# A change to a kernel

A Trainium2 kernel in raw Bass. Each change is traced through the code before it is run; then its result is given, and at the end why.

## The inputs

From the reference program:

~~~python
D_MODEL = 1024
BATCH = 1
SEQ = 1024
DEPTH = 1
DEC_BATCH = 8
DEC_SEQ = 1
PAST_LEN = 8192
PAGE_SIZE = 128
POOL_WIDTH = D_MODEL // 2
POOL_WINDOWS = (2, 4, 8, 16)
N_POOL_GROUPS = len(POOL_WINDOWS)
POOL_GROUP_DIM = POOL_WIDTH // N_POOL_GROUPS
POOL_STATE_LEN = max(POOL_WINDOWS) - 1
N_HEADS = 8
QK_NOPE_DIM = 64
QK_ROPE_DIM = 32
QK_HEAD_DIM = QK_NOPE_DIM + QK_ROPE_DIM
V_HEAD_DIM = 64
MLA_WIDTH = N_HEADS * V_HEAD_DIM
Q_LORA_RANK = 384
KV_LORA_RANK = 256
MIX_WIDTH = POOL_WIDTH + MLA_WIDTH
IN_WIDTH = POOL_WIDTH + Q_LORA_RANK + KV_LORA_RANK + QK_ROPE_DIM
D_FF = 2816
CONV_WIDTH = 3
CONV_STATE_LEN = CONV_WIDTH - 1
ROPE_BASE = 10000.0
RMS_EPS = 1e-6
Q_BLOCK = 128
kernel_name = "hymba_pool_mla_convffn_step"
~~~

The reference program's inputs, by name, type and shape:

~~~text
x_prompt: float32 [1, 1024, 1024]
x_sample: float32 [8, 1, 1024]
cache_ckv: float32 [1, 640, 128, 256]
cache_kpe: float32 [1, 640, 128, 32]
state_pool: float32 [1, 8, 15, 512]
state_conv: float32 [1, 8, 2, 2816]
page_table: int32 [8, 64]
g_mix: float32 [1, 1024]
w_in: float32 [1, 1024, 1184]
g_q_a: float32 [1, 384]
w_uq: float32 [1, 384, 768]
g_qn: float32 [1, 80]
g_kv_a: float32 [1, 256]
w_uk: float32 [1, 256, 8, 64]
g_kn: float32 [1, 80]
w_uv: float32 [1, 256, 8, 64]
w_pool: float32 [1, 4, 128, 128]
s_pool: float32 [1, 512]
g_out: float32 [1, 1024]
w_o: float32 [1, 1024, 1024]
g_ffn: float32 [1, 1024]
w_gate: float32 [1, 1024, 2816]
w_up: float32 [1, 1024, 2816]
conv_w: float32 [1, 3, 2816]
conv_b: float32 [1, 2816]
w_down: float32 [1, 2816, 1024]
~~~

## The kernel

This version passes the check below. Parts that the changes do not touch are left out, as marked.

~~~python
from contextlib import ExitStack
import math
import numpy as np
import concourse.bass as bass
from concourse import mybir
F32 = mybir.dt.float32
F32R = mybir.dt.float32r
I32 = mybir.dt.int32
ALU = mybir.AluOpType
ACT = mybir.ActivationFunctionType
AX = mybir.AxisListType
P = 128
# ... lines 13 to 15 left out
NB = 8
PAST = 8192
# ... lines 18 to 24 left out
NH, DN, DR, DV = 8, 64, 32, 64
DH = DN + DR
# ... lines 27 to 82 left out
def inputs_and_heads(nc, io, keep):
# ... lines 84 to 87 left out
    with ExitStack() as stack:
# ... lines 89 to 124 left out
        keep.counts = c.at("counts", [P, 4, 16], F32, free_raw + 4480)
# ... lines 126 to 148 left out
        keep.projected, keep.u_out, keep.kpe_out, keep.state_kept = projected, u_out, kpe_out, state_kept
        keep.u_kept, keep.q_kept, keep.kv_kept, keep.w_kv_in = u_kept, q_kept, kv_kept, w_kv_in
        keep.q_turned, keep.kv_turned, keep.stored_kv = q_turned, kv_turned, stored_kv
        keep.roped, keep.w_lo_done, keep.pages_in = roped, w_lo_done, pages_in
# ... lines 153 to 212 left out
        def _(act):
# ... lines 214 to 222 left out
            def hi(n):
                for half in range(2):
# ... lines 225 to 227 left out
                    nc.scalar.activation(hT_hi[:, n % 2, 4 * half:4 * half + 4, :],
                                         tr[:, half, :].rearrange("p (c t) -> p c t", t=P),
                                         ACT.Copy).then_inc(hi_done, 1)
            def latents(n):
# ... lines 232 to 242 left out
                nc.scalar.activation(u_nat[:, b, :], out[:, b, 0, 0:PW], ACT.Copy).then_inc(u_out, 1)
# ... lines 244 to 246 left out
            def kept_u(n):
                i, bu = ORDER[n], POST[n][0]
                act.wait_ge(u_turned, n + 1)
                if i < PT:
                    nc.scalar.activation(keep.uT[:, :, HIST + i * P:HIST + (i + 1) * P],
                                         tr[:, bu, :].rearrange("p (g t) -> p g t", t=P), ACT.Copy).then_inc(u_kept, 1)
                else:
                    nc.scalar.activation(keep.usT[:, :, :, HIST],
                                         tr[:, bu, :].rearrange("p (g t) -> p g t", t=P)[:, :, 0:NB],
                                         ACT.Copy).then_inc(u_kept, 1)
            def kept_latents(n):
# ... lines 258 to 260 left out
                nc.scalar.activation(keep.cqT[:, :, cols], tr[:, bq, 0:RQ].rearrange("p (g t) -> p g t", t=P),
                                     ACT.Copy).then_inc(q_kept, 1)
                act.wait_ge(kv_turned, n + 1)
                nc.scalar.activation(keep.ckvT[:, :, cols], tr[:, bk, 0:RK].rearrange("p (g t) -> p g t", t=P),
                                     ACT.Copy).then_inc(kv_kept, 1)
            def keep_state():
                act.wait_ge(state_turned, 1)
                nc.scalar.activation(keep.usT[:, :, :, 0:HIST],
                                     tr[:, 1, :].rearrange("p (g n) -> p g n", n=P)[:, :, 0:NB * HIST]
                                     .rearrange("p g (b r) -> p g b r", r=HIST), ACT.Copy).then_inc(state_kept, 1)
# ... lines 271 to 275 left out
            for k in range(DC):
                act.wait_ge(w_in[k % WB], 16 * (k // WB + 1))
                nc.scalar.activation(w_hi[:, k, :], w_raw[k % WB], ACT.Copy, scale=g_mix[:, k:k + 1]).then_inc(w_hi_done, 1)
# ... lines 279 to 511 left out
class Heads:
    HALF = 512
    def __init__(self, nc, io, keep, c, tr, out):
        self.nc, self.io, self.keep, self.T, self.out = nc, io, keep, tr, out
# ... lines 516 to 535 left out
        self.sq_k = place("sq_k", [P, NH * DN])
# ... lines 537 to 549 left out
        self.u_hi = [c.at(f"{n}_hi", [P, RK // P, NH * DN], F32R, half + 8 * D * i) for i, n in enumerate(("uk", "uv"))]
        self.u_lo = [c.at(f"{n}_lo", [P, RK // P, NH * DN], F32R, half + 8 * D * i + 4 * D) for i, n in enumerate(("uk", "uv"))]
# ... lines 552 to 566 left out
        keep.mask_in = c.sem("mask_in")
# ... lines 568 to 580 left out
    def sync(self, sp):
        nc, io, keep, consts = self.nc, self.io, self.keep, self.consts
        col = lambda ap, a, n: ap[0, a:a + n].rearrange("(p o) -> p o", o=1)
        sp.wait_ge(keep.projected, NT)
        with nc.allow_non_contiguous_dma(reason="gains as columns, a few hundred values"):
            for j, name in enumerate(("g_qn", "g_kn")):
                sp.dma_start(self.g_col[0:DN + HR, j:j + 1], col(io[name], 0, DN + HR)).then_inc(consts, 16)
                sp.dma_start(self.g_col[DN + HR:DH, j:j + 1], col(io[name], DN, HR)).then_inc(consts, 16)
            sp.dma_start(self.s_pool[:], io["s_pool"][0].rearrange("(g p) -> p g", p=P)).then_inc(consts, 16)
        sp.dma_start(self.w_pool[:], io["w_pool"][0].rearrange("g c d -> c g d")).then_inc(consts, 16)
        for j, name in enumerate(("g_qn", "g_kn")):
            sp.dma_start(self.g_row[:, j, 0:DN + HR], row_broadcast(io[name], DN + HR)).then_inc(consts, 16)
        sp.dma_start(keep.causal[:], io["causal"]).then_inc(keep.mask_in, 16)
    def project(self, pe, i, between=None):
        nc, keep, w_uk, w_uq = self.nc, self.keep, self.keep.w_uk, self.w_uq
# ... lines 596 to 638 left out
        nc, keep, T, number, units = self.nc, self.keep, self.T, self.number, self.units
# ... lines 640 to 690 left out
    def weights_hi(self, act, keep_last_u):
        nc, keep, G = self.nc, self.keep, 4 * DH
        act.wait_ge(keep.w_kv_in, 32)
        act.wait_ge(keep.projected, NT)
        nc.scalar.activation(self.u_hi[0][:], self.u_raw[0][:], ACT.Copy).then_inc(self.w_halved, 1)
# ... lines 696 to 698 left out
        for k in range(RQ // P):
            for g in range(2):
                nc.scalar.activation(self.uq_hi[2 * k + g], self.w_uq[:, k, g * G:(g + 1) * G], ACT.Copy)\
                  .then_inc(self.w_halved, 1)
    def latents_hi(self, act, i):
# ... lines 704 to 708 left out
        self.nc.scalar.activation(self.lat_hi[i % 2][:], self.lat[:, :, i * P:(i + 1) * P], ACT.Copy)\
          .then_inc(self.lat_hi_done, 1)
    def scalar(self, act, keep_last_u, keep_last_latents):
        nc, keep, T, number = self.nc, self.keep, self.T, self.number
        sq_q, sq_k, sq_e, kpe_ss, s_pool = self.sq_q, self.sq_k, self.sq_e, self.kpe_ss, self.s_pool
        step = Steps(act, self.act_step)
# ... lines 715 to 732 left out
        def keep_units(i, us):
            for u in us:
# ... lines 735 to 740 left out
                if u == 0:
                    nc.scalar.activation(keep.v[:, i, :], t[:, :], ACT.Copy).then_inc(self.unit_out, 1)
                elif u < 3:
                    nc.scalar.activation(keep.kT[:, hs, cols], heads, ACT.Copy).then_inc(self.unit_out, 1)
                else:
                    if i == 0 and u == 3:
                        act.wait_ge(self.gains, 1)
                    nc.scalar.activation(keep.qT[:, hs, cols], heads, ACT.Copy,
# ... lines 749 to 751 left out
        nc.scalar.activation(self.u_hi[1][:], self.u_raw[1][:], ACT.Copy).then_inc(self.w_halved, 1)
# ... lines 753 to 768 left out
        def keep_pooled(g, j):
            n = number["y", g, j]
            act.wait_ge(self.units, n + 1)
            nc.scalar.activation(keep.mixT[:, g, j * self.HALF:(j + 1) * self.HALF], T[:, n % 2, 0:self.HALF], ACT.Copy,
# ... lines 773 to 778 left out
        for g in range(4):
            last = nc.scalar.activation(keep.mixT[:, g, SEQ:TOK], T[:, n % 2, g * NB:(g + 1) * NB], ACT.Copy,
# ... lines 781 to 800 left out
    def vector(self, dve):
        nc, keep = self.nc, self.keep
# ... lines 803 to 805 left out
        step = Steps(dve, self.dve_step)
        def constants():
# ... lines 808 to 812 left out
            step(nc.vector.tensor_copy(g_row[:, :, DN + HR:DH], g_row[:, :, DN:DN + HR]))
# ... lines 814 to 819 left out
        def sums(i):
            dve.wait_ge(self.squared, i + 1)
            step(nc.vector.tensor_reduce(ss[:, 0, :], sq_q[:].rearrange("p (h d) -> p h d", d=DH), AX.X, ALU.add))
            step(nc.vector.tensor_reduce(ss[:, 1, :], sq_k[:].rearrange("p (h d) -> p h d", d=DN), AX.X, ALU.add))
# ... lines 824 to 826 left out
        def scale_heads(i):
# ... lines 828 to 839 left out
            rq = rs[:, 0:NH].unsqueeze(2).to_broadcast([P, NH, DH])
            rk = rs[:, NH:2 * NH].unsqueeze(2)
# ... lines 842 to 846 left out
            nc.vector.tensor_tensor(k_nat[:, b, :, 0:DN], K.rearrange("p (h d) -> p h d", d=DN),
                                    rk.to_broadcast([P, NH, DN]), ALU.mult)
            nc.vector.tensor_tensor(k_nat[:, b, :, DN:DH], keep.kpe[:, i:i + 1, :].to_broadcast([P, NH, DR]),
                                    rk.to_broadcast([P, NH, DR]), ALU.mult).then_inc(self.k_ready, 1)
# ... lines 851 to 877 left out
        step(nc.vector.tensor_tensor(keep.q_s[:], q_nat[0:NB, b], g_row[0:NB, 0:1, :].to_broadcast([NB, NH, DH]),
# ... lines 879 to 881 left out
    def gpsimd(self, pool):
        nc, keep, q_nat, rot = self.nc, self.keep, self.q_nat, self.rot
        step = Steps(pool, self.pool_step)
        def rotate(i):
            pool.wait_ge(self.q_scaled, i + 1)
            a, b_ = q_nat[:, i % 2, :, DN:DN + HR], q_nat[:, i % 2, :, DN + HR:DH]
            cos = keep.cos[:, i:i + 1, :].to_broadcast([P, NH, HR])
            sin = keep.sin[:, i:i + 1, :].to_broadcast([P, NH, HR])
# ... lines 890 to 899 left out
def attend_prompt(nc, io, keep):
    with ExitStack() as stack:
# ... lines 902 to 908 left out
        S = c.ps("S", [P, 2, SEQ])
        T = c.ps("T", [P, 2, 512])
        O = c.ps("O", [P, 2, 512])
        scored, masked, maxed, exped, normed = (c.sem(n) for n in ("scored", "masked", "maxed", "exped", "normed"))
# ... lines 913 to 922 left out
        w_ukT = [c.at(f"w_ukT{n}", [DN, NH, P], F32, keep.dead + 4 * D + 8 * D * n) for n in range(2)]
        mirrorT = c.at("mirrorT", [DN, NH, NB], F32, keep.dead + 40 * D)
# ... lines 925 to 947 left out
        def _(pool):
# ... lines 949 to 954 left out
            pool.dma_start(keep.q_dram.rearrange("b (h d) -> b h d", h=NH), keep.q_s[:, :, DN:DH]).then_inc(q_stored, 16)
            step(nc.gpsimd.memset(keep.s_new[:], MASKED))
            step(nc.gpsimd.tensor_scalar(off, keep.own[:], 1.0, -MASKED, ALU.subtract, ALU.mult))
            step(nc.gpsimd.tensor_tensor(mine, keep.own[:], keep.s_own[:].unsqueeze(1).to_broadcast([NB, NB, NH]),
# ... lines 959 to 975 left out
            nc.gpsimd.tensor_tensor(keep.w_row, keep.v_row, stat[BETA].unsqueeze(2).to_broadcast([NB, NH, DN]), ALU.mult)\
# ... lines 977 to 981 left out
            pool.dma_start(keep.w_mirror, row_broadcast(keep.w_dram[0:1, :], NH * DN)).then_inc(row_in, 16)
            pool.dma_start(keep.coef[:].rearrange("p b h -> p (b h)"), row_broadcast(keep.coef_dram, NB * NH))\
# ... lines 984 to 986 left out
            for ck in range(2):
                nc.gpsimd.tensor_tensor(keep.fresh[:, 0, ck, :].rearrange("p (h d) -> p h d", h=NH),
                                        keep.w_mirror.rearrange("p (h d) -> p h d", h=NH),
                                        keep.u[:, ck, 0, :].unsqueeze(2).to_broadcast([P, NH, DN]), ALU.mult)\
# ... lines 991 to 1001 left out
        def _(pe):
            def score(n):
# ... lines 1004 to 1011 left out
                last.then_inc(scored, 1)
            def prepare(u):
# ... lines 1014 to 1016 left out
                if what == "w":
                    for j in range(4):
                        h, ck = divmod(4 * k + j, 2)
                        last = nc.tensor.transpose(t[0:DN, j * P:(j + 1) * P], keep.w_uk[:, ck, h * DN:(h + 1) * DN],
                                                   keep.ident[:])
                elif what == "q":
                    pe.wait_ge(arm_made, 1)
                    for h in range(NH):
                        last = nc.tensor.transpose(t[0:DN, h * NB:(h + 1) * NB], keep.v_row[:, h, :],
# ... lines 1026 to 1068 left out
        def _(dve):
            step = Steps(dve, reflect_step)
            def reflect():
                q = keep.q_s[:, :, 0:DN]
# ... lines 1073 to 1077 left out
                step(nc.vector.tensor_tensor(keep.v_row, q, ge.unsqueeze(2).to_broadcast([NB, NH, DN]), ALU.mult))
# ... lines 1079 to 1082 left out
            def peak(n):
                _, i, _ = items[n]
                dve.wait_ge(scored, n + 1)
# ... lines 1086 to 1113 left out
        def _(act):
# ... lines 1115 to 1122 left out
            def keep_p(n):
                if n % 2 == 0 and n >= 4:
                    act.wait_ge(mixed, n // 2 - 1)
                for u in range(first_unit[n], end_unit[n]):
                    act.wait_ge(turned, u + 1)
                    dst, src = keep_unit(u)
                    nc.scalar.activation(dst, src, ACT.Copy).then_inc(kept, 1)
            def keep_out(s):
                hp, i, _ = items[2 * s]
                act.wait_ge(mixed, s + 1)
                nc.scalar.activation(keep.mixT[:, 4 + hp, i * P:(i + 1) * P], O[:, s % 2, 0:P], ACT.Copy)\
# ... lines 1134 to 1144 left out
            def keep_prepared(u):
# ... lines 1146 to 1148 left out
                if what == "w":
                    for ck in range(2):
                        last = nc.scalar.activation(w_ukT[ck][:, 2 * k:2 * k + 2, :],
                                                    t[0:DN].rearrange("p (a c k) -> p a c k", a=2, c=2)[:, :, ck, :], ACT.Copy)
                elif what == "q":
                    last = nc.scalar.activation(mirrorT[:].rearrange("p h b -> p (h b)"), t[0:DN, 0:NH * NB], ACT.Copy)
                else:
                    last = nc.scalar.activation(keep.u[:], t[:, 0:2 * NH * NB].rearrange("p (c h b) -> p c b h", c=2, h=NH),
                                                ACT.Copy)
                last.then_inc(kept, 1)
            def split_w(ck):
                act.wait_ge(w_made, ck + 1)
                nc.scalar.activation(keep.w_hi[:, 0, ck, :], keep.fresh[:, 0, ck, :], ACT.Copy).then_inc(w_hi_set, 1)
# ... lines 1162 to 1180 left out
TILES = PAST // P
PAIRS = TILES // 2
WIDE = NH * DN
RING = CHUNKS * 3 // 2
RAWS = (TILES + 1) * NH
CELLS = RAWS + 2 * TILES * NH + TILES
# ... lines 1187 to 1196 left out
    par = b % 2
# ... lines 1198 to 1207 left out
def cache_and_merge(nc, io, keep):
    START, PACE = 36, 7
    with ExitStack() as stack:
# ... lines 1211 to 1217 left out
        probs = c.at("probs", [P, TILES + 1, NH], F32, near + 32 * D)
        assert near + 32 * D + 4 * (TILES + 1) * NH <= wide
# ... lines 1220 to 1242 left out
        cut = [0, RAWS, RAWS + TILES * NH, RAWS + 2 * TILES * NH, CELLS]
        raw, rot, ss = (cells[:, :, cut[n]:cut[n + 1]].rearrange("p a (t h) -> p a t h", h=NH) for n in range(3))
# ... lines 1245 to 1250 left out
        head_rows = after("head_rows", [P, TILES, NH])
# ... lines 1252 to 1274 left out
        KS = banks[:, 0:4, :].rearrange("p (t a) n -> p t a n", a=2)
        KK, SQ = KS[:, :, 0, :], KS[:, :, 1, :]
# ... lines 1277 to 1287 left out
        keyed, squared, summed, scored = c.sem("keyed"), c.sem("squared"), c.sem("summed"), c.sem("scored")
# ... lines 1289 to 1322 left out
        keep.half_done, keep.h_lo_done, keep.x1_half, keep.x1_stored = half_done, h_lo_done, x1_half, stored
        keep.tiles_stored = [16 * len(range(n, NT, XS)) for n in range(XS)]
# ... lines 1325 to 1328 left out
        def _(sp):
# ... lines 1330 to 1357 left out
            sp.wait_ge(summed, NB * TILES)
# ... lines 1359 to 1370 left out
                if i + 3 < PT:
                    sp.wait_ge(half_done, 2 * i + 2)
                    load_m(i + 3)
                sp.wait_ge(x1_half, 2 * i + 2)
                sp.dma_start(keep.x_dram[i, 0:width(i), :], x[i % XS][0:width(i), :]).then_inc(stored[i % XS], 16)
                if i + XS < NT:
                    sp.wait_ge(normed, i + 1)
                    sp.wait_ge(stored[i % XS], 16 * (i // XS + 1))
                    if i + XS < PT:
                        load_x(i + XS)
                    else:
                        sp.dma_start(x[PT % XS][0:NB, :], io["x_sample"].rearrange("b s d -> (b s) d")).then_inc(x_in[PT % XS], 16)
                if i == HEADS_AT:
                    sp.wait_ge(head_out, 1)
                    mlp.load(sp, 0, 0)
                if i == TURN_AT:
                    mlp.load(sp, 1, 0)
            mlp.sync(sp)
            down.sync(sp)
            for n in range(XS):
                sp.wait_ge(stored[n], keep.tiles_stored[n])
        PARTS = ((0, TILES * 3 // 4), (TILES * 3 // 4, TILES))
        def sequences(eng, body, last=None):
            for b in range(NB):
                body(b % 2, b, b // 2)
        @block.gpsimd
        def _(pool):
            def chunk_sums(i):
                n = width(i)
                pool.wait_ge(mix_squared, i + 1)
                step(nc.gpsimd.tensor_tensor(msq[:, :, 0:2, 0:n], msq[:, :, 0:2, 0:n], msq[:, :, 2:4, 0:n], ALU.add))
                nc.gpsimd.tensor_tensor(msq[:, :, 0, 0:n], msq[:, :, 0, 0:n], msq[:, :, 1, 0:n], ALU.add)\
                  .then_inc(chunks_added, 1)
            step = Steps(pool, pool_step)
            def product(b, u):
                par, k, made = b % 2, 2 * (u % 4), b * PAIRS + u
                if u == 0:
                    pool.wait_ge(q_in[par], 16 * (b // 2 + 1))
                if u % 4 == 0:
                    pool.wait_ge(slot_in[par * CHUNKS + u // 4], 32 * (b // 2 + 1))
                if made >= 2:
                    pool.wait_ge(product_read, made - 1)
                keys = kpe[:, (b * CHUNKS + u // 4) % RING, k * DR:(k + 2) * DR].rearrange("p (k d) -> p k d", d=DR)
                nc.gpsimd.tensor_tensor(products[u % 2][:].rearrange("p (k h) d -> p k h d", h=NH),
                                        keys.unsqueeze(2).to_broadcast([P, 2, NH, DR]),
                                        q_row[par].rearrange("p (h d) -> p h d", d=DR).unsqueeze(1)
                                        .to_broadcast([P, 2, NH, DR]), ALU.mult).then_inc(product_made, 1)
            def tail_mean(b, a=0, z=TILES):
                mean = ss[:, b % 2, a:z]
                if b >= 1 and a == 0:
                    pool.wait_ge(shifted, b)
                pool.wait_ge(summed, b * TILES + z)
                pool.wait_ge(pe_summed, b * CHUNKS + z // 8)
                step(nc.gpsimd.tensor_tensor(mean, mean, kss[:, b % 2, a:z].unsqueeze(2)
                                             .to_broadcast([P, z - a, NH]), ALU.add))
# ... lines 1426 to 1431 stand in the diff
                pool.wait_ge(averaged, b + 1 + part)
                pool.wait_ge(guessed, b + 1 + part)
                step(newton_rsqrt(nc.gpsimd, step, guess[:, a:z], ss[:, b % 2, a:z], guess[:, a:z], tmp[:, a:z]))
            def tail_scale(b, a=0, z=TILES):
                step(nc.gpsimd.tensor_tensor(raw[:, b % 2, a:z], raw[:, b % 2, a:z], guess[:, a:z], ALU.mult))
            def tail_own(b):
                nc.gpsimd.tensor_copy(raw[:, b % 2, TILES, :], keep.s_new[:, b, :]).then_inc(complete, 1)
            def tail_shift(b):
                pool.wait_ge(reduced, b + 1)
                nc.gpsimd.tensor_tensor(raw[:, b % 2], raw[:, b % 2], top_all[:].unsqueeze(1)
                                        .to_broadcast([P, TILES + 1, NH]), ALU.subtract).then_inc(shifted, 1)
            def paced(b, n):
                pool.wait_ge(summed, (b - 1) * TILES + START + PACE * n // 2)
                gather(nc, io, keep, b, (n,))
            def sequence(par, b, r):
                for n in range(PAIRS):
                    if b == 0 and n % 4 == 0 and 4 <= n < 4 * (CHUNKS - 2):
                        pool.wait_ge(summed, 2 * n)
                        gather(nc, io, keep, 0, (n // 4 + 2,))
                    product(b, n)
                    if b >= 1:
                        if n == MEAN_AT:
                            tail_mean(b - 1)
                        if n == RAW_AT:
                            tail_raw(b - 1)
                        if n == NORM_AT:
                            tail_norm(b - 1)
                        if n == OWN_AT:
                            tail_scale(b - 1)
                            tail_own(b - 1)
                        if n == SHIFT_AT:
                            tail_shift(b - 1)
                    if b + 1 < NB and n in GATHER_AT:
                        if GATHER_AT[n][0] == 0:
                            if b == 0:
                                pool.wait_ge(keep.mixed_stored, 16 * (1 + NH // 2))
                            else:
                                pool.wait_ge(weighted, b)
                        for k in GATHER_AT[n]:
                            paced(b + 1, k)
                    if b == NB - 1 and n == 26:
                        tail_mean(b, *PARTS[0])
                        tail_raw(b, *PARTS[0])
                    if b == NB - 1 and n == 29:
                        tail_norm(b, 0, *PARTS[0])
                        tail_scale(b, *PARTS[0])
            gather(nc, io, keep, 0, (1, 2))
            sequences(pool, sequence)
            chunk_sums(0)
            b = NB - 1
            tail_mean(b, *PARTS[1])
            tail_raw(b, *PARTS[1])
            tail_norm(b, 1, *PARTS[1])
            tail_scale(b, *PARTS[1])
            tail_own(b)
# ... lines 1487 to 1492 left out
        def _(pe):
# ... lines 1494 to 1510 left out
                    pe.wait_ge(reduced, b)
                nc.tensor.transpose(topT, top[:], keep.ident[:]).then_inc(top_turned, 1)
            def spread_top(b):
                pe.wait_ge(diag_set, b + 1)
                nc.tensor.matmul(spread, keep.ones[0:NH, :], diag[:], start=True, stop=True).then_inc(top_spread, 1)
            def keys(par, b, n):
                pe.wait_ge(lo_done, b * PAIRS + n + 1)
                for t in range(2):
                    if n >= 1 or b > 0:
                        pe.wait_ge(scored, b * TILES + 2 * n + t - 1)
                    terms = [(x, w, ck) for ck in range(2) for x, w in ((hi, w_hi), (hi, w_lo), (lo, w_hi))]
                    for m, (x, w, ck) in enumerate(terms):
                        last = nc.tensor.matmul(KK[:, t, :], x[:, n % 2, t, ck, :], w[:, par, ck, :],
                                                start=(m == 0), stop=(m == 5))
                    last.then_inc(keyed, 1)
            def weigh(par, b):
                pe.wait_ge(probs_done, b + 1)
                if b > 0:
                    pe.wait_ge(ctx_out, b)
                for t in range(TILES + 1):
                    q = t % 4
                    v = lat[par][t // 8][:, (t % 8) * RK:(t % 8 + 1) * RK] if t < TILES else keep.ckv_s[:]
                    last = nc.tensor.matmul(CT[q * 32:q * 32 + NH, 0:RK], probs[:, t, :], v, start=(t < 4),
                                            stop=(t >= TILES - 3))
                last.then_inc(weighted, 1)
            def sequence(par, b, r):
                first, final = (b == n for n in (0, NB - 1))
                if first:
                    turn(par, b, r, 0)
                for n in range(PAIRS):
                    if n == 0 and not first:
                        pe.wait_ge(w_set, b)
                    if n == 11 and not first:
                        turn_top(b - 1)
                    if n == 13 and not first:
                        spread_top(b - 1)
                    if n == 18 and not first:
                        weigh(1 - par, b - 1)
                    if n + 1 < PAIRS:
                        turn(par, b, r, n + 1)
                    elif not final:
                        turn(1 - par, b + 1, r + par, 0)
                    keys(par, b, n)
            def sum_squares(i):
                n = width(i)
                pe.wait_ge(chunks_added, i + 1)
                if i >= 1:
                    pe.wait_ge(mix_averaged, i)
                for a in range(2):
                    last = nc.tensor.matmul(SS[0:n, a, :], msq[:, a, 0, 0:n], keep.ones[:], start=True, stop=True)
                last.then_inc(mix_summed, 1)
            def project(i, a):
                n = width(i)
                pe.wait_ge(m_lo_done, i + 1)
                if i >= 1:
# ... lines 1566 to 1571 stand in the diff
                            if i == 0 and q == 0:
                                pe.wait_ge(w_o_lo_done, 2 * k + g + 1)
                            last = nc.tensor.matmul(OUT[0:n, a, g, :], h[:, k, 0:n], w[:, k, g * 512:(g + 1) * 512],
                                                    start=(k == 4 * a and q == 0), stop=(k == 4 * a + 3 and q == 2))
                    if i == 0 and k == 1:
                        sum_squares(0)
                    if i == 1 and k == 0:
                        sum_squares(1)
                    if i == 1 and k == 1:
                        spread_top(NB - 1)
                    if k == 5 and i >= 1:
                        turn_hidden(i - 1)
                    if k == 6 and 1 <= i < NT - 1:
                        sum_squares(i + 1)
                last.then_inc(half_done, 1)
            def turn_hidden(i):
                n = width(i)
                pe.wait_ge(normed, i + 1)
                if i == 0:
                    pe.wait_ge(lo_done, NB * PAIRS)
                if i == PT:
                    for k in range(DC):
                        last = nc.tensor.transpose(T[:, 0, k * NB:(k + 1) * NB], h2[0:n, k * P:(k + 1) * P],
                                                   keep.ident[0:n, 0:n])
                    last.then_inc(h_turned, 1)
                    return
                for u in range(2):
                    if i >= 1:
                        pe.wait_ge(h_lo_done, 2 * i - 1 + u)
                    for j in range(4):
                        k = 4 * u + j
                        last = nc.tensor.transpose(T[:, u, j * P:j * P + n], h2[0:n, k * P:(k + 1) * P], keep.ident[0:n, 0:n])
                    last.then_inc(h_turned, 1)
            def fold_heads():
                pe.wait_ge(totalled, NB)
                pe.wait_ge(ctx_out, NB)
                nc.tensor.matmul(L, keep.ones[:], keep.total[:].rearrange("p b h -> p (b h)"), start=True, stop=True)\
                  .then_inc(sums_made, 1)
                for b in range(NB):
                    for ck in range(2):
                        last = nc.tensor.matmul(F[:, b, ck, :], keep.ctx[:, b, ck * P:(ck + 1) * P], keep.fold[:],
                                                start=True, stop=True)
                last.then_inc(folded, 1)
            def heads():
                pe.wait_ge(fold_out, 1)
                pe.wait_ge(w_uv_in, 16)
                for h in range(NH):
                    for ck in range(2):
                        last = nc.tensor.matmul(O[:, h * DV:(h + 1) * DV], ctxT[:, ck, h, :],
                                                keep.w_uv[:, ck, h * DV:(h + 1) * DV], start=(ck == 0), stop=(ck == 1))
                last.then_inc(head_out, 1)
            def turn_heads():
                pe.wait_ge(head_normed, 1)
                for g in range(4):
                    last = nc.tensor.transpose(OT[:, g * NB:(g + 1) * NB], out[:, g * P:(g + 1) * P],
# ... lines 1627 to 1647 left out
        def _(act):
            def sequence(par, b, r):
                later = b > 0
                for n in range(PAIRS):
                    act.wait_ge(turned, b * PAIRS + n + 1)
                    if n >= 2 or later:
                        act.wait_ge(keyed, b * TILES + 2 * n - 2)
                    nc.scalar.activation(hi[:, n % 2], TT[:, n % 2, :].rearrange("p (t c k) -> p t c k", t=2, c=2),
                                         ACT.Copy).then_inc(hi_done, 1)
# ... lines 1657 to 1677 left out
            def split_w_o(j):
                k, g = divmod(j, 2)
                act.wait_ge(w_o_in[g], 16 * (k + 1))
                if j == 0:
                    act.wait_ge(weighted, NB - 1)
                nc.scalar.activation(w_o_hi[:, k, g * 512:(g + 1) * 512], w_raw[g][:], ACT.Copy,
                                     scale=keep.g_out[:, k:k + 1]).then_inc(w_o_hi_done, 1)
            def square_mixed(i):
                n = width(i)
                if i < PT:
                    act.wait_ge(m_in[i % 3], 16 * (i // 3 + 1))
                else:
                    act.wait_ge(m_s_in, 16)
                    act.wait_ge(head_kept, 1)
                if i >= 1:
                    act.wait_ge(mix_summed, i)
                nc.scalar.activation(msq[:, :, :, 0:n].rearrange("p a k t -> p (a k) t"), mixed(i)[:], ACT.Square)\
                  .then_inc(mix_squared, 1)
            def split_mixed(i):
                if 2 <= i < PT:
                    act.wait_ge(half_done, 2 * i - 2)
                nc.scalar.activation(mixed_hi(i)[:], mixed(i)[:], ACT.Copy).then_inc(m_hi_done, 1)
            def guess_mixed(i):
                act.wait_ge(mix_averaged, i + 1)
                mix_steps(nc.scalar.activation(mix_log[:], mix_mean[:], ACT.Ln))
                nc.scalar.activation(mix_guess[:], mix_log[:], ACT.Exp, scale=-0.5).then_inc(mix_guessed, 1)
            def norm(i):
                n = width(i)
                act.wait_ge(x1_half, 2 * i + 2)
                if i >= 1:
                    act.wait_ge(h_turned, 2 * i)
                norm_steps(nc.scalar.activation(h2[0:n], x[i % XS][0:n], ACT.Square, accum_out=ssx[0:n, i:i + 1]))
                norm_steps(nc.scalar.activation(x_log[0:n], ssx[0:n, i:i + 1], ACT.Ln, bias=eps[0:n], scale=1.0 / D))
                nc.scalar.activation(x_guess[0:n], x_log[0:n], ACT.Exp, scale=-0.5).then_inc(x_guessed, 1)
            def hidden_hi(i):
                n = width(i)
                if i == 0:
                    act.wait_ge(weighted, NB)
                if i == PT:
                    act.wait_ge(h_turned, 2 * i + 1)
                    nc.scalar.activation(keep.h_hi[:, :, SEQ:TOK], T[:, 0, 0:DC * NB].rearrange("p (c t) -> p c t", t=NB),
                                         ACT.Copy).then_inc(h_hi_done, 1)
                    return
                for u in range(2):
                    act.wait_ge(h_turned, 2 * i + u + 1)
                    nc.scalar.activation(keep.h_hi[:, 4 * u:4 * u + 4, i * P:i * P + n],
                                         T[:, u, :].rearrange("p (c t) -> p c t", t=P)[:, :, 0:n],
                                         ACT.Copy).then_inc(h_hi_done, 1)
            def square_rotary(par, b, n):
                act.wait_ge(slot_in[par * CHUNKS + n], 32 * (b // 2 + 1))
                if n >= 1 or b > 0:
                    act.wait_ge(pe_summed, b * CHUNKS + n)
                nc.scalar.activation(kpe_sq[:].rearrange("p k d -> p (k d)"), kpe[:, (b * CHUNKS + n) % RING, :], ACT.Square)\
                  .then_inc(kpe_squared, 1)
            def squares(par, b, n):
                for t in range(2):
                    act.wait_ge(keyed, b * TILES + 2 * n + t + 1)
# ... lines 1735 to 1740 stand in the diff
            def guess_norms(b, part=0, a=0, z=TILES):
                act.wait_ge(averaged, b + 1 + part)
                nc.scalar.activation(tmp[:, a:z], ss[:, b % 2, a:z], ACT.Ln).then_inc(act_step, 1)
                act.wait_ge(act_step, b + 1 + part)
                nc.scalar.activation(guess[:, a:z], tmp[:, a:z], ACT.Exp, scale=-0.5).then_inc(guessed, 1)
            def exp(par, b):
                act.wait_ge(shifted, b + 1)
                if b > 0:
                    act.wait_ge(weighted, b)
                nc.scalar.activation(probs[:], raw[:, par], ACT.Exp).then_inc(probs_done, 1)
            sequences(act, sequence)
            squares(1, NB - 1, PAIRS - 1)
            for j in range(len(HALF_AT), 2 * DC):
                split_w_o(j)
                if j == 2 * DC - 2:
                    guess_norms(NB - 1, 1, *PARTS[1])
            mix_steps, norm_steps = Steps(act, mix_step), Steps(act, norm_step)
            act.wait_ge(eps_set, 1)
            guess_mixed(0)
            square_mixed(1)
            split_mixed(1)
            for i in range(NT):
                if i + 1 < NT:
                    guess_mixed(i + 1)
                norm(i)
                if i == 0:
                    exp(1, NB - 1)
                if i == FOLD_AT:
                    act.wait_ge(folded, 1)
                    act.wait_ge(sums_read, 1)
                    nc.scalar.activation(ctxT.rearrange("p c h b -> p b c h"), F, ACT.Copy).then_inc(fold_out, 1)
                if i + 2 < NT:
                    square_mixed(i + 2)
                    split_mixed(i + 2)
                if i == PT - 1:
                    mlp.hi(act, 0, 16)
                hidden_hi(i)
            mlp.scalar(act, lambda: down.hi(act, 0))
            down.scalar(act)
        @block.vector
        def _(dve):
            def refresh(b, ck):
                if ck == 0:
                    dve.wait_ge(w_in, 16 * b)
                    if b > 1:
                        dve.wait_ge(keyed, b * TILES - TILES)
                nc.vector.tensor_tensor(fresh[:, b % 2, ck, :].rearrange("p (h d) -> p h d", h=NH),
                                        w_row.rearrange("p (h d) -> p h d", h=NH),
                                        keep.u[:, ck, b, :].unsqueeze(2).to_broadcast([P, NH, DN]), ALU.mult)\
                  .then_inc(w_step, 1)
            def refresh_sum(b, ck):
                dve.wait_ge(w_step, 2 * (b - 1) + ck + 1)
                nc.vector.tensor_tensor(fresh[:, b % 2, ck, :], fresh[:, b % 2, ck, :], keep.w_uk[:, ck, :], ALU.add)\
                  .then_inc(w_made, 1)
            def refresh_lo(b, ck):
# ... lines 1796 to 1800 left out
            def sequence(par, b, r):
                later = b > 0
                for n in range(PAIRS):
                    dve.wait_ge(hi_done, b * PAIRS + n + 1)
                    if n >= 2 or later:
                        dve.wait_ge(keyed, b * TILES + 2 * n - 2)
# ... lines 1807 to 1843 left out
                n = width(i)
                dve.wait_ge(mix_summed, i + 1)
                if i >= 1:
                    dve.wait_ge(mix_guessed, i)
                nc.vector.tensor_scalar(mix_mean[0:n], SS[0:n, :, 0], 1.0 / PW, EPS, ALU.mult, ALU.add)\
                  .then_inc(mix_averaged, 1)
                dve.wait_ge(mix_averaged, i + 1)
                dve.wait_ge(mix_guessed, i + 1)
                steps(newton_rsqrt(nc.vector, steps, r_mix[:, i % 2], mix_mean[:], mix_guess[:], mix_log[:]))
            def add(i, a):
                n = width(i)
                xs = x[i % XS][0:n]
                if a == 0:
                    dve.wait_ge(x_in[i % XS], 16 * (i // XS + 1))
                else:
                    dve.wait_ge(x1_half, 2 * i + 1)
                dve.wait_ge(half_done, 2 * i + a + 1)
                nc.vector.scalar_tensor_tensor(out=xs, in0=OUT[0:n, a].rearrange("p g n -> p (g n)"),
                                               scalar=r_mix[0:n, i % 2, a:a + 1], in1=xs,
                                               op0=ALU.mult, op1=ALU.add).then_inc(x1_half, 1)
            def norm_x1(i):
                n = width(i)
                dve.wait_ge(x_guessed, i + 1)
                steps(nc.vector.tensor_scalar(x_mean[0:n], ssx[0:n, i:i + 1], 1.0 / D, EPS, ALU.mult, ALU.add))
                steps(newton_rsqrt(nc.vector, steps, r_x1[0:n], x_mean[0:n], x_guess[0:n], x_log[0:n]))
                nc.vector.scalar_tensor_tensor(out=h2[0:n], in0=x[i % XS][0:n], scalar=r_x1[0:n], in1=g_ffn[0:n],
                                               op0=ALU.mult, op1=ALU.mult).then_inc(normed, 1)
            def hidden_lo(i):
                n = width(i)
                if i == PT:
                    dve.wait_ge(h_hi_done, 2 * i + 1)
                    nc.vector.tensor_tensor(keep.h_lo[:, :, SEQ:TOK], T[:, 0, 0:DC * NB].rearrange("p (c t) -> p c t", t=NB),
                                            keep.h_hi[:, :, SEQ:TOK].bitcast(F32), ALU.subtract).then_inc(h_lo_done, 1)
                    return
                for u in range(2):
                    dve.wait_ge(h_hi_done, 2 * i + u + 1)
                    nc.vector.tensor_tensor(keep.h_lo[:, 4 * u:4 * u + 4, i * P:i * P + n],
                                            T[:, u, :].rearrange("p (c t) -> p c t", t=P)[:, :, 0:n],
                                            keep.h_hi[:, 4 * u:4 * u + 4, i * P:i * P + n].bitcast(F32),
                                            ALU.subtract).then_inc(h_lo_done, 1)
            def head_sums():
                dve.wait_ge(sums_made, 1)
                dve.wait_ge(folded, 1)
                nc.vector.tensor_tensor(own, keep.own[:], L[0:NB].rearrange("p (b h) -> p b h", h=NH), ALU.mult)\
                  .then_inc(sums_read, 1)
                dve.wait_ge(sums_read, 1)
                steps(nc.vector.tensor_reduce(total, own.rearrange("p b h -> p h b"), AX.X, ALU.add))
                steps(nc.vector.reciprocal(inv, total))
            def head_norm():
                dve.wait_ge(head_out, 1)
                nc.vector.tensor_tensor(out.rearrange("p (h d) -> p h d", d=DV), O.rearrange("p (h d) -> p h d", d=DV),
                                        inv.unsqueeze(2).to_broadcast([NB, NH, DV]), ALU.mult).then_inc(head_normed, 1)
            def head_keep():
                dve.wait_ge(head_turned, 1)
                nc.vector.tensor_copy(m_s[:, 4:8, :].rearrange("p g b -> p (g b)"), OT).then_inc(head_kept, 1)
# ... lines 1899 to 1906 stand in the diff
                dve.wait_ge(product_made, b * PAIRS + u + 1)
                nc.vector.tensor_reduce(rot[:, par, 2 * u:2 * u + 2, :].rearrange("p t h -> p (t h)"), products[u % 2][:],
                                        AX.X, ALU.add).then_inc(product_read, 1)
            def rotary_sums(par, b, n):
                dve.wait_ge(kpe_squared, b * CHUNKS + n + 1)
                nc.vector.tensor_reduce(kss[:, par, 8 * n:8 * n + 8], kpe_sq[:], AX.X, ALU.add)\
                  .then_inc(pe_summed, 1)
            def tail(par, b, n):
                if n == TOP_AT:
                    dve.wait_ge(complete, b + 1)
                    nc.vector.tensor_reduce(top[:], raw[:, par].rearrange("p t h -> p h t"), AX.X, ALU.max)\
                      .then_inc(maxed, 1)
                elif n == PEAK_AT:
                    dve.wait_ge(top_turned, b + 1)
                    nc.vector.tensor_reduce(peak[:], topT, AX.X, ALU.max).then_inc(peaked, 1)
                    dve.wait_ge(peaked, b + 1)
                    nc.vector.tensor_scalar(diag[:], keep.ident[0:NH, 0:NH], peak[:], None, ALU.mult)\
                      .then_inc(diag_set, 1)
                elif n == SPREAD_AT:
                    dve.wait_ge(top_spread, b + 1)
                    nc.vector.tensor_copy(top_all[:], spread).then_inc(reduced, 1)
                elif n == TOTAL_AT:
                    dve.wait_ge(probs_done, b + 1)
                    nc.vector.tensor_reduce(keep.total[:, bass.ds(b, 1), :].rearrange("p o h -> p (o h)"),
                                            probs[:].rearrange("p t h -> p h t"), AX.X, ALU.add)\
                      .then_inc(totalled, 1)
                elif n == CTX_AT:
                    dve.wait_ge(weighted, b + 1)
                    nc.vector.tensor_scalar(keep.ctx[:, bass.ds(b, 1), :].rearrange("p o c -> p (o c)"), CT[:, 0:RK],
                                            1.0, None, ALU.mult).then_inc(ctx_out, 1)
            step = Steps(dve, dve_step)
            nc.vector.memset(CT[:], 0.0)
            sequences(dve, sequence)
            sums(1, NB - 1, PAIRS - 1)
            for u in range(PAIRS - PRODUCT_LAG, PAIRS):
                rotary_scores(1, NB - 1, u)
            for j in range(len(HALF_AT), 2 * DC):
                split_w_o(j)
            steps = Steps(dve, add_step)
            nc.vector.memset(eps[:], EPS).then_inc(eps_set, 1)
            dve.wait_ge(g_ffn_in, 16)
            average_mixed(0)
            for i in range(NT):
                add(i, 0)
                if i == 0:
                    tail(1, NB - 1, TOP_AT)
                    split_mixed(1)
                if 1 <= i < NT - 1:
                    average_mixed(i + 1)
                if i == TURN_AT:
                    head_keep()
                add(i, 1)
                if i == 0:
                    average_mixed(1)
# ... lines 1961 to 1979 left out
class GateAndUp:
    def __init__(self, nc, io, keep, c):
        self.nc, self.io, self.keep = nc, io, keep
        at, newc_size = keep.after_uv, (4 * FC * (2 + NB) + 31) // 32 * 32
        self.free = at + newc_size + 4 * FC * TOK
        keep.newc = c.at("newc", [P, FC, 2 + NB], F32, at)
        keep.gT = c.at("gT", [P, FC, TOK], F32, at + newc_size)
# ... lines 1987 to 1997 left out
        self.raw = (keep.gate_raw, up_raw[:])
# ... lines 1999 to 2012 left out
        keep.down_in = [c.sem(f"down_in{n}") for n in range(2)]
        keep.mlp = self
# ... lines 2015 to 2019 left out
    def load(self, sp, kind, f):
        w = self.io[("w_gate", "w_up")[kind]][0].rearrange("(k p) n -> p k n", p=P)
        sp.dma_start(self.raw[kind], w[:, :, bass.ds(f * P, P)]).then_inc(self.raw_in[kind], 16)
    def sync(self, sp):
        io, keep, rows = self.io, self.keep, self.rows
# ... lines 2025 to 2028 left out
        for par in range(2):
# ... lines 2030 to 2036 left out
        nc, keep, GU = self.nc, self.keep, (self.G, self.U)
# ... lines 2038 to 2066 left out
    def hi(self, act, kind, n_in):
        act.wait_ge(self.raw_in[kind], n_in)
        self.nc.scalar.activation(self.w_hi[kind], self.raw[kind], ACT.Copy).then_inc(self.hi_done[kind], 1)
    def scalar(self, act, before_last_exp):
        nc, keep = self.nc, self.keep
# ... lines 2072 to 2076 left out
        def chunk(f, first, last):
# ... lines 2078 to 2080 left out
            nc.scalar.activation(self.gate[:, 2:2 + TOK].rearrange("p (j t) -> p j t", j=3), self.G, ACT.Copy)\
# ... lines 2082 to 2092 left out
    def lo(self, dve, kind, f):
        dve.wait_ge(self.hi_done[kind], f + 1)
        self.nc.vector.tensor_tensor(self.w_lo[kind], self.raw[kind], self.w_hi[kind].bitcast(F32),
                                     ALU.subtract).then_inc(self.lo_done[kind], 1)
    def vector(self, dve, before_last_sigmoid):
        nc, keep = self.nc, self.keep
# ... lines 2099 to 2147 left out
class Down:
# ... lines 2149 to 2157 left out
    def __init__(self, nc, io, keep, c):
        self.nc, self.io, self.keep = nc, io, keep
# ... lines 2160 to 2164 left out
        self.raw = [keep.down_raw[:, 0, :], keep.down_raw[:, 1, :]] + [more[:, n, :] for n in range(self.RING - 2)]
# ... lines 2166 to 2195 left out
    def sync(self, sp):
        RING = self.RING
        sp.wait_ge(self.keep.mlp.ready[1], FC)
        for m, (q, f) in enumerate(self.chunks):
# ... lines 2200 to 2205 left out
            sp.dma_start(self.raw[m % RING], self.io["w_down"][0, f * P:(f + 1) * P, :]).then_inc(self.w_in[m % RING], 16)
    def gpsimd(self, pool):
        io, keep, y, y_s, RUNS = self.io, self.keep, self.y, self.y_s, self.RUNS
# ... lines 2209 to 2243 left out
    def tensor(self, pe):
        nc, keep, mlp, RUNS, GROUP = self.nc, self.keep, self.keep.mlp, self.RUNS, self.GROUP
# ... lines 2246 to 2253 left out
        def decode(m, f):
# ... lines 2255 to 2257 left out
            for n in range(self.QUARTERS):
                rows, cols = self.quarter(n)
                last = nc.tensor.matmul(self.S_OUT[rows], keep.gT[:, f, SEQ:TOK], self.raw[m % self.RING][:, cols],
# ... lines 2261 to 2288 left out
    def scalar(self, act):
        nc, keep = self.nc, self.keep
        def keep_new(us):
            for u in us:
                a, z = self.NEW[u]
                act.wait_ge(self.new_turned, u + 1)
                nc.scalar.activation(self.new_rows[:, a * P:z * P], self.T[u % 2][0:2 + NB, 0:(z - a) * P], ACT.Copy)\
# ... lines 2296 to 2300 left out
    def hi(self, act, m):
        nc, keep = self.nc, self.keep
# ... lines 2303 to 2309 left out
        nc.scalar.activation(self.w_hi[b], self.raw[m % self.RING], ACT.Copy).then_inc(self.w_hi_done, 1)
        nc.scalar.activation(self.g_hi[b][:, 0:(z - a) * P], keep.gT[:, f, a * P:z * P], ACT.Copy)\
          .then_inc(self.g_hi_done, 1)
    def lo(self, dve, m):
        nc, keep = self.nc, self.keep
# ... lines 2315 to 2317 left out
        nc.vector.tensor_tensor(self.w_lo[b], self.raw[m % self.RING], self.w_hi[b].bitcast(F32),
# ... lines 2319 to 2352 left out
def program(nc, io):
    with ExitStack() as stack:
        c = Ctx(nc, stack, "keep")
        keep = Keep()
        SEMAPHORES.taken = []
        keep.slot_in = [nc.alloc_semaphore(f"keep_slot_in{n}") for n in range(2 * CHUNKS)]
        keep.mixed_stored = nc.alloc_semaphore("keep_mixed_stored")
        keep.mixed_dram = nc.dram_tensor("mixed_scratch", (P, MIX // P, TOK), F32, kind="Internal").ap()
        keep.w_dram = nc.dram_tensor("mirror_scratch", (NB, NH * DN), F32, kind="Internal").ap()
        keep.coef_dram = nc.dram_tensor("coef_scratch", (NB, NH), F32, kind="Internal").ap()
        keep.q_dram = nc.dram_tensor("rotary_scratch", (NB, NH * DR), F32, kind="Internal").ap()
        keep.x_dram = nc.dram_tensor("x_scratch", (NT, P, D), F32, kind="Internal").ap()
        keep.ident = c.sb("ident", [P, P])
        keep.ones = c.sb("ones", [P, P])
        keep.sub_row = c.sb("sub_row", [P, 1])
        keep.fold = c.sb("fold", [P, NH])
        keep.own = c.sb("own", [NB, NB, NH])
        keep.g_out = c.sb("g_out", [P, DC])
        keep.total = c.sb("total", [P, NB, NH])
        keep.ctx = c.sb("ctx", [P, NB, RK])
        keep.q_s = keep.ctx[0:NB].rearrange("p b c -> p (b c)")[:, NH * DH:2 * NH * DH].rearrange("p (h d) -> p h d", h=NH)
        rows = keep.ctx[0:NB].rearrange("p b c -> p (b c)")
        keep.v_row = rows[:, 0:NH * DN].rearrange("p (h d) -> p h d", h=NH)
        keep.mirror = rows[:, NH * DN:NH * DN + 11 * NH].rearrange("p (n h) -> p n h", h=NH)
        keep.scratch = rows[:, NH * DN + 11 * NH:NH * DN + 11 * NH + 2 * NB * NH]
        keep.w_row = rows[:, 2 * NH * DH:2 * NH * DH + NH * DN].rearrange("p (h d) -> p h d", h=NH)
        keep.w_uv = c.sb("w_uv", [P, RK // P, NH * DV])
        keep.w_mirror = keep.w_uv[:, 1, :]
        keep.after_uv = nc.sbuf_base
        keep.gate_raw = keep.w_uv[:].rearrange("p c (a n) -> p (c a) n", n=P)
        keep.down_raw = keep.ctx[:].rearrange("p (t a) c -> p t (a c)", t=2)
        with ExitStack() as attention:
            c = Ctx(nc, attention, "attn")
            keep.w_uk = c.sb("w_uk", [P, RK // P, NH * DN])
# ... lines 2387 to 2393 left out
            keep.coef = c.sb("coef", [P, NB, NH])
            keep.ckv_s = c.sb("ckv_s", [P, RK])
            keep.spare_end = nc.sbuf_base
            with ExitStack() as late:
# ... lines 2398 to 2404 left out
                with ExitStack() as mid:
# ... lines 2406 to 2422 left out
                    keep.w_hi = far.at("w_hi", [P, 2, 2, NH * DN], F32R, keep.dead)
                    keep.w_lo = far.at("w_lo", [P, 2, 2, NH * DN], F32R, keep.dead + 8 * D)
                    keep.fresh = far.at("fresh", [P, 2, 2, NH * DN], F32, keep.dead + 8 * D)
# ... lines 2426 to 2480 left out
~~~

## The check

Each version is built for the chip and then run in the instruction-level simulator with its race detector on. The run must end, and the outputs must be finite and agree with the reference within bounds. A version can fail by a data race, a semaphore race, a deadlock, NaN or inf, wrong values, a read of memory that it has not written, or a refusal by the build. The simulator fills memory that was never written with NaN and refuses most reads of bytes that still belong to an earlier tile.

## Change 1, to the kernel above

~~~diff
--- before.py
+++ after.py
@@ -1426,6 +1426,8 @@
                 nc.gpsimd.tensor_scalar(mean, mean, 1.0 / DH, EPS, ALU.mult, ALU.add).then_inc(averaged, 1)
             def tail_raw(b, a=0, z=TILES):
                 pool.wait_ge(scored, b * TILES + z)
+                step(nc.gpsimd.tensor_tensor(raw[:, b % 2, a:z], raw[:, b % 2, a:z],
+                                             keep.coef[:, b, :].unsqueeze(1).to_broadcast([P, z - a, NH]), ALU.mult))
                 pool.wait_ge(product_read, b * PAIRS + z // 2)
                 step(nc.gpsimd.tensor_tensor(raw[:, b % 2, a:z], raw[:, b % 2, a:z], rot[:, b % 2, a:z], ALU.add))
             def tail_norm(b, part=0, a=0, z=TILES):
@@ -1566,6 +1568,7 @@
                     pe.wait_ge(x1_half, 2 * i - 1 + a)
                 else:
                     pe.wait_ge(summed, NB * TILES - 1 + a)
+                    pe.wait_ge(scored, NB * TILES - 1 + a)
                 for k in range(4 * a, 4 * a + 4):
                     for q, (h, w) in enumerate(((mixed_hi(i), w_o_hi), (mixed_hi(i), w_o_lo), (mixed_lo(i), w_o_hi))):
                         for g in range(2):
@@ -1735,6 +1738,8 @@
                     if n >= 1 or b > 0:
                         act.wait_ge(summed, b * TILES + 2 * n + t - 1)
                     nc.scalar.activation(SQ[:, t, :], KK[:, t, :], ACT.Square).then_inc(squared, 1)
+                    nc.scalar.activation(raw[:, par, 2 * n + t, :], KK[:, t, :].rearrange("p (h d) -> p h d", d=DN)[:, :, 0],
+                                         ACT.Copy).then_inc(scored, 1)
             def split_w(b, ck):
                 act.wait_ge(w_made, 2 * (b - 1) + ck + 1)
                 nc.scalar.activation(w_hi[:, b % 2, ck, :], fresh[:, b % 2, ck, :], ACT.Copy).then_inc(w_hi_set, 1)
@@ -1899,8 +1904,6 @@
             def sums(par, b, n, tiles=(0, 1)):
                 for t in tiles:
                     dve.wait_ge(squared, b * TILES + 2 * n + t + 1)
-                    nc.vector.tensor_tensor(raw[:, par, 2 * n + t, :], KK[:, t, :].rearrange("p (h d) -> p h d", d=DN)[:, :, 0],
-                                            keep.coef[:, b, :], ALU.mult).then_inc(scored, 1)
                     nc.vector.tensor_reduce(ss[:, par, 2 * n + t, :], SQ[:, t, :].rearrange("p (h d) -> p h d", d=DN),
                                             AX.X, ALU.add).then_inc(summed, 1)
             def rotary_scores(par, b, u):
~~~

### Trace

1. Hunks in order.
   - Pool `tail_raw`: adds an in-place multiply of `raw[:, b % 2, a:z]` by `keep.coef[:, b, :]`, wrapped in `step`, between the waits on `scored` and `product_read`.
   - PE `project`: adds `pe.wait_ge(scored, NB * TILES - 1 + a)` at i = 0.
   - ACT `squares`: adds a Copy of column 0 of each head of `KK[:, t, :]` into `raw`, incrementing `scored`.
   - DVE `sums`: removes the multiply that read KK and `coef`, wrote `raw` and incremented `scored`.

2. Values. Before: raw = K0·coef, then `raw + rot`. After: raw = K0, then raw·coef, then `+ rot`. The multiply precedes the add, so `rot` stays unscaled. TILES = 64, and each sequence calls `tail_raw` over 0..64, except b = 7, which uses 0..48 and 48..64. Those parts are disjoint, so each cell is multiplied once. Tile 64 comes from `tail_own` and is outside `a:z`, as it was outside the old multiply. Same arithmetic.

3. Operands. KK is PSUM: `[P, 8, 64][:, :, 0]` is [P, 8], stride 64, read by ACT, which may read PSUM. The output `raw[:, par, 2n+t, :]` is [P, 8] in SBUF. On Pool, `raw` and `coef` are SBUF; `coef[:, b, :].unsqueeze(1)` broadcasts to [P, z-a, 8]. No PSUM reaches GpSimd. Legal.

4. Is KK overwritten too early? PE `keys` waits `scored >= b*TILES + 2n + t - 1`. Tile T needs T-1 increments, meaning tiles up to T-2, the previous user of the same half. For b = 0, n = 1, t = 0 that is 1; for b = 3, n = 10, t = 1 it is 212; for the last tile, 510. The old chain DVE-after-`squared` also covered the Square's read of KK. Now Square and Copy are adjacent on ACT, whose queue the Trainium skill's PSUM page calls strict FIFO, and both only read KK. The Copy's increment follows the Square. Protection remains.

5. Bank sharing. KS is four banks, KK[t] in 2t and SQ[t] in 2t+1. ACT's Copy touches bank 2t while DVE reduces 2t+1, and PE may write only the other KK half. The removal takes DVE off the KK banks. Copy t = 0 against PE writing tile 1 means banks 0 and 2: no conflict.

6. Does `project` collide with the last Copy? `summed` used to imply `scored`, both being on DVE; that implication is gone. If OUT lies on these four banks, part a covers 2a and 2a+1. At a = 0 the added wait is 511, which includes tile 510 (half 0); at a = 1 it is 512, tile 511 (half 1). The added line restores exactly the lost order.

7. Can ACT write `raw` over live cells? Parity b % 2 last held sequence b-2. Its final reader is `exp`, also on ACT, which waits `shifted >= b-1`; that sits after Pool's shift, whose wait on `reduced` follows DVE's max through `top_turned` and `top_spread`. The call site of `exp` is left out, but PE's `weigh(1 - par, b - 1)` at n = 18 needs `probs_done`, so it falls within the next sequence. ACT's later writes are ordered after it by waits: in `squares`, ACT first waits on a `keyed` count that PE increments only after `weigh`'s wait on `probs_done`.

8. Pool's read after ACT's write: `pool.wait_ge(scored, b*64 + z)` precedes the multiply. For b = 0 that is 64; for b = 7 part 0, 496, while ACT may still write tiles 48..63, disjoint. The multiply-to-add dependency on Pool goes through `step`, the same wrapper that separates `tail_mean`'s dependent operations.

9. Is `coef` still alive when Pool reads it later than DVE did? It is allocated in the attention scope beside `ckv_s`, which `weigh(NB-1)` reads still later. SP's `wait_ge(summed, NB * TILES)` admits loads whose targets are left out; no printed line places one on `coef`.

10. Deadlock? ACT's own waits (`keyed`, `summed`) are unchanged, and `scored` no longer needs DVE. PE's `keys` therefore depends on less. For b = 7 at n = 26, Pool already waits `summed` 496, which requires tile 495 squared; its Copy is next on ACT. `project`'s 512 comes from `squares(1, NB - 1, PAIRS - 1)`, which waits only for work preceding `project`. No cycle.

11. `scored` has one incrementer, ACT, 512 counts in total, all waits monotone. `sums` keeps its `squared` wait for SQ.

12. Weighing: no fault follows. The riskiest access is the last ACT read of KK against `project`, closed by `pe.wait_ge(scored, NB * TILES - 1 + a)`. The residual doubt is an unseen reuse of `coef`. The forecast is a pass.

Verdict before the run: it passes the check (chance of passing: 86 in 100).

### Result

The version passed the check. It also gave the right result on a Trainium2 chip.

## Why change 1 passed

A near version failed with a data race:

~~~text
PsumBankConflict: PSUM bank conflict (core 0): PE WRITE(ca_banks) and the earlier Activation READ(ca_banks) both use PSUM bank 0, partitions 0-31, and nothing orders them: the earlier instruction is Activation instruction #1849 and engine PE is only synchronized with Activation instructions through #1848.
Prior Instruction I-18512 : ACT Activation out=[dt.float32@ca_cells_5494_set+2104:[[3216, 128], [1, 8]]] in=[dt.float32@ca_banks_set:[[4096, 128], [64, 8]], 0, 1, 0] func=ActivationFunctionType.Copy  update:S[ca_scored]++1
[cut]
~~~

From that version to this one:

~~~diff
--- before.py
+++ after.py
@@ -1569,4 +1569,5 @@
                 else:
                     pe.wait_ge(summed, NB * TILES - 1 + a)
+                    pe.wait_ge(scored, NB * TILES - 1 + a)
                 for k in range(4 * a, 4 * a + 4):
                     for q, (h, w) in enumerate(((mixed_hi(i), w_o_hi), (mixed_hi(i), w_o_lo), (mixed_lo(i), w_o_hi))):
~~~

The riskiest place is the handover of the four banks from the last key tiles to PE's `project(0, a)`. Before the change, one DVE queue did the `KK` multiply and then the reduce that increments `summed`, so PE's `summed` wait also covered the last `KK` read. Now ACT does Square and then Copy, and `summed` follows only from Square. The added line `pe.wait_ge(scored, NB * TILES - 1 + a)` covers the Copy: 511 for a = 0, 512 for a = 1.

The near version lacks exactly that line. Its message names a PE write to bank 0 against Activation #1849, a Copy that updates `ca_scored`; PE was ordered only through #1848, likely the Square before it. The row step 3216 is 2 × 1608 cells; 2104 − 1608 = 496 = 62 × 8, so the Copy is tile 62 of an odd sequence. With b = 7 that is tile 510, the one the 511th increment marks; the PE instruction is unnamed, likely the first `OUT` matmul.

The rule, from the Trainium skill's PSUM page and the message: two engines on one bank and quadrant need an order. In the loop, `keys` already waits on `scored`. The near version on a chip: not run.

The trace in hindsight. The forecast was right. Step 6 decided it: it saw that `summed` used to imply `scored` and that the new wait restores the order, 511 for tile 510 and 512 for tile 511. The message confirms its condition "If OUT lies on these four banks" for bank 0. One clause is too strong: step 10's "`scored` no longer needs DVE" holds only for the increment itself, since ACT still waits on DVE's `summed` before every Square after the first two, and the Copy follows the Square; that dependence reaches only earlier tiles, so the conclusion of no cycle stands. Recounted: 1, 212 and 510 in step 4, 496 in step 8, 512 increments in step 11. Step 6 rested on the unprinted placement of `OUT`, step 7 partly on the unprinted call of `exp`, and step 9 on unprinted load targets. The simulator reported no race on `coef`; the right chip result does not by itself prove that order.

To carry over. When a read of PSUM moves to another engine, check each later writer of that bank that waited on the old engine's semaphore: it may have been ordered only through that engine's program order and may need a wait on the moved read itself.
